# A change to a kernel

A Trainium2 kernel in raw Bass. Each change is traced through the code before it is run; then its result is given, and at the end why.

## The inputs

From the reference program:

~~~python
D_MODEL = 1024
BATCH = 1
SEQ = 256
DEPTH = 1
PLE_DIM = 256
HEAD_DIM = 64
D_MIX = D_MODEL
SB_HEADS = D_MIX // 2 // HEAD_DIM
RET_HEADS = D_MIX // 2 // HEAD_DIM
SB_WIDTH = SB_HEADS * HEAD_DIM
RET_WIDTH = RET_HEADS * HEAD_DIM
D_IN = 3 * SB_WIDTH + 4 * RET_WIDTH
Q_BLOCK = 128
RET_CHUNK = 128
ROPE_BASE = 10000.0
N_EXPERTS = 32
TOP_K = 4
D_EXPERT = D_MODEL
SWIGLU_LIMIT = 7.0
SWIGLU_ALPHA = 1.702
MOE_BLOCK = 128
EPS = 1e-6
GRID_W = 64
N_Q_HEADS = 8
N_KV_HEADS = 2
Q_PER_KV = N_Q_HEADS // N_KV_HEADS
ATTN_WIDTH = N_Q_HEADS * HEAD_DIM
KV_WIDTH = N_KV_HEADS * HEAD_DIM
ROPE_THETA = 10000.0
AXIAL_DIM = HEAD_DIM // 2
SSD_D_INNER = D_MODEL
SSD_HEADDIM = 64
SSD_HEADS = SSD_D_INNER // SSD_HEADDIM
SSD_GROUPS = 2
SSD_HEADS_PER_GROUP = SSD_HEADS // SSD_GROUPS
SSD_STATE = 128
CONV_K = 5
CHUNK = 128
CONV_CH = SSD_D_INNER + 2 * SSD_GROUPS * SSD_STATE
N_BRANCH = 2
D_FF = ((8 * D_MODEL // 3 + 255) // 256) * 256
D_IN_PROJ = sum(IN_SPLITS)
def setup_inputs(seed=0):
    out = dict(first_inputs(seed))
    for name, value in second_inputs(seed + 1).items():
        if name != "x":
            out[name + "_2"] = value
    return out
def setup_inputs(seed=0):
    import zlib
    import numpy as np
    out = dict(_drawn_inputs(seed))
    spreads = {}
    factors = {'sb_q_gain': 2.984,
     'b_up_gate': 4.549,
     'b_down': 5.169,
     'g_ple_norm': 8.0,
     'q_norm_2': 8.0,
     'k_norm_2': 8.0,
     'conv_b_2': 2.752}
    for name, (base, spread) in spreads.items():
        noise = np.random.default_rng([zlib.crc32(name.encode()), seed]).standard_normal(out[name].shape)
        drawn = base * np.exp(spread * noise) if base else spread * noise
        out[name] = __import__('jax').numpy.asarray(drawn.astype(out[name].dtype))
    for name, factor in factors.items():
        out[name] = (out[name] * factor).astype(out[name].dtype)
    return out
~~~

## The kernel

This version passes the check below. Parts that the changes do not touch are left out, as marked.

~~~python
from contextlib import ExitStack
import numpy as np
import concourse.bass as bass
from concourse import mybir
F32 = mybir.dt.float32
F32R = mybir.dt.float32r
I32 = mybir.dt.int32
U32 = mybir.dt.uint32
ALU = mybir.AluOpType
ACT = mybir.ActivationFunctionType
AX = mybir.AxisListType
P = 128
T = 256
NTB = T // P
D = 1024
KC = D // P
HD = 64
NH = 8
NSEG = 7
SEG_ORDER = (0, 1, 3, 2, 4, 5, 6)
E = 32
# ... lines 22 to 27 stand in the diff
SLOT = 2048
RING = 12
RAW = 6
BUF = 3
EXPERT_SLOT = (1, 2, 3, 4, 5, 0, 6, 7, 8, 9, 10, 11)
PER_EXPERT = 12
# ... lines 34 to 36 left out
C_ID = 0
# ... lines 38 to 41 left out
C_DM = C_SBM + 3 * P
C_SLOT = C_DM + NH * 2 * P
C_EXP = C_SLOT + PASSES * P
# ... lines 45 to 51 stand in the diff
NVEC = V_CB + CC
B_SBQ, B_SBK, B_RQ, B_RK, B_Q2, B_K2 = (i * HD for i in range(6))
B_GG = 6 * HD
# ... lines 55 to 66 left out
def constants():
    c = np.zeros((P, NCONST), np.float32)
    i = np.arange(P)
    row, col = i[:, None], i[None, :]
# ... lines 71 to 80 left out
    for h in range(NH):
        at = C_DM + h * 2 * P
# ... lines 83 to 85 left out
    for p in range(PASSES):
        c[:, C_SLOT + p * P:C_SLOT + (p + 1) * P] = CAP * p + col % CAP
# ... lines 88 to 90 left out
    inv = np.float32(10000.0) ** (-np.arange(0, half, 2, dtype=np.float32) / np.float32(half))
    for tb in range(NTB):
        t = tb * P + i
# ... lines 94 to 99 stand in the diff
    w_in, w_out, w_up, w_down_e = a["w_in"][0], a["w_out"][0], a["w_up_gate"][0], a["w_down"][0]
    w_in2 = a["w_in_2"][0]
    pieces, number = [], {}
# ... lines 103 to 116 left out
    before_experts = len(pieces)
# ... lines 118 to 145 left out
        before = sum(1 for k in keys if raw_slot(k) == s and number[k] <= number[key])
        return 16 * (before + (ROUNDS if number[key] >= late else 0))
    def slot_fills(s):
        return sum(1 for k in keys if number[k] < late and raw_slot(k) == s) if s < RAW else 0
    with ExitStack() as ctx:
        def sb(name, cols, dt=F32, parts=P):
            return ctx.enter_context(nc.sbuf_tensor(name, [parts, cols], dt))
        sems = {}
        def sem(name):
            return sems[name]
        names = ("consts consts_late vecs gains x_in0 x_in1 late_in post2_in w_used dve_step act_step vecT_ps vecT "
                 "rms xn xnT_ps xnT_high xnT w_high w_low yt_high ybT_high pT_high attT_high attn_out first_rows sb_z_read proj_sb head_sq head_sd "
# ... lines 158 to 164 stand in the diff
                 "xs_ps xs cb_ps cb z_sb abc e_sub e_exp w_ssd y_ssd y_mul mixed mixT_ps mixT_high mixT post1_in "
                 "post_sd x4 silu_f ffn_act out_stored done").split()
        for n in names:
            sems[n] = ctx.enter_context(nc.semaphore(n))
        landed = [ctx.enter_context(nc.semaphore(f"landed{s}")) for s in range(RING)]
        ring = sb("ring", RING * SLOT)
        cst = sb("cst", NCONST)
        bc = sb("bc", NBC)
        arena = sb("arena", 22 * 1024)
# ... lines 174 to 182 stand in the diff
        PS = ctx.enter_context(nc.psum_tensor("PS", [P, 8, 512], F32))
# ... lines 184 to 189 stand in the diff
        def t3(ap, b):
            return ap.rearrange("p (b n) -> p b n", b=b)
        def banks(b, n):
            return PS[:, b:b + n, :].rearrange("p b n -> p (b n)")
        def parts_at(name, byte, cols):
            return nc.alloc_sbuf_tensor_at(name, [P, cols], F32R, offset=byte)[:, :]
        def pair(name, at_high, at_low, cols):
            return (parts_at(name + "_h", arena_byte + 4 * at_high, cols), parts_at(name + "_l", arena_byte + 4 * at_low, cols))
        X = area(0, 2048)
        XN = area(2048, 2048)
        XNT = pair("XNT", 4096, 6144, 2048)
        PR = [area(8192 + 1024 * g, 1024) for g in range(NSEG)]
        QKT = [area(15360 + 1024 * (s % 2), 1024) for s in range(4)]
        YT = pair("YT", 17408, 8192, 2048)
        SBT = [area(19456 + 768 * j, 768) for j in range(4)]
        WR = area(19456, 3072)
        YB = PR[3]
# ... lines 207 to 230 stand in the diff
        QK = area(14384, 1280)
        VV = area(15664, 256)
        KD = area(15920, 512)
# ... lines 234 to 255 left out
        PROD = [area(20480 + 512 * j, 512) for j in range(2)]
# ... lines 257 to 259 left out
        def slot(s):
            return ring[:, s * SLOT:(s + 1) * SLOT]
# ... lines 262 to 269 left out
            def link(ins):
                n[0] += 1
                ins.then_inc(sem(name), 1)
                eng.wait_ge(sem(name), n[0])
            return link, n
        def bcast(ap, mid):
            return ap.unsqueeze(1).to_broadcast([ap.shape[0], mid, ap.shape[1]])
        def spread_last(ap, n):
            return ap.unsqueeze(2).to_broadcast([ap.shape[0], ap.shape[1], n])
# ... lines 279 to 289 left out
        def _(sp):
# ... lines 291 to 295 left out
            def fetch(key):
                src, chunks, width = pieces[number[key]]
                s = raw_slot(key)
                sp.dma_start(slot(s)[:, 0:chunks * width].rearrange("p (k n) -> p k n", k=chunks), src).then_inc(landed[s], 16)
            for tb in range(NTB):
                sp.dma_start(X[:, tb * D:(tb + 1) * D], a["x"][0, tb * P:(tb + 1) * P, :]).then_inc(sem(("x_in0", "x_in1")[tb]), 16)
# ... lines 302 to 305 left out
            for at, name in GAINS:
                n = a[name].shape[1]
                sp.dma_start(bc[:, at:at + n], a[name].to_broadcast([P, n])).then_inc(sem("gains"), 16)
            for key in keys[3:RAW]:
                load(key)
            sp.dma_start(cst[:, C_EARLY:], a["consts"][:, C_EARLY:]).then_inc(sem("consts_late"), 16)
            for key in keys[RAW:late]:
                load(key)
            def expert_load(e, j):
# ... lines 315 to 320 left out
                sp.dma_start(dst, src).then_inc(landed[EXPERT_SLOT[j]], 16)
            def expert_loads(e, turn):
                for j in range(PER_EXPERT):
                    sp.wait_ge(sem("w_used"), turn * PER_EXPERT + (before_experts - PER_EXPERT + j + 1))
                    expert_load(e, j)
            for j, s in enumerate(EXPERT_SLOT):
                if s < RAW:
                    sp.wait_ge(sem("w_low"), max(n for n in range(late) if n % RAW == s) + 1)
                else:
                    sp.wait_ge(sem("w_used"), before_experts)
# ... lines 331 to 341 left out
                            sp.wait_ge(sem("w_used"), (p * E + e) * PER_EXPERT + (before_experts + PER_EXPERT * (E + 1)))
                            sp.sem_inc(sem("pass_end"), 1)
                        with sp.Else():
                            sp.wait_ge(sem("w_used"), (p * E + e) * PER_EXPERT + (before_experts + PER_EXPERT * E))
# ... lines 346 to 350 left out
                    sp.wait_ge(sem("w_used"), before_experts + PER_EXPERT * (ROUNDS - 1) + j + 1)
# ... lines 352 to 354 left out
                    sp.wait_ge(sem("w_used"), before_experts + PER_EXPERT * (E - 1) + j + 1)
# ... lines 356 to 366 left out
        def _(pe):
# ... lines 368 to 411 left out
                ins.then_inc(sem("w_used"), 1)
# ... lines 413 to 421 left out
                ins.then_inc(sem("w_used"), 1)
# ... lines 423 to 429 left out
                ins.then_inc(sem("w_used"), 1)
# ... lines 431 to 442 left out
                ins.then_inc(sem("w_used"), 1)
            pe.wait_ge(sem("consts"), 16)
            pe.wait_ge(sem("xn"), 1)
# ... lines 446 to 449 left out
            def seg(g, half):
                at = SEG_ORDER.index(g)
                if half == 0 and at >= 2:
                    pe.wait_ge(sem("proj_sb"), at - 1)
# ... lines 454 to 547 left out
            m = t3(MASK, 2)
            nc.tensor.matmul(PS[:, 1, 0:E], cc(C_LT), m[:, 0, :], start=True, stop=True)
            nc.tensor.matmul(PS[:, 1, E:2 * E], cc(C_ONE), m[:, 0, :], start=True, stop=False)
            nc.tensor.matmul(PS[:, 1, E:2 * E], cc(C_LT), m[:, 1, :], start=False, stop=True)
            nc.tensor.matmul(PS[:, 1, 2 * E:3 * E], cc(C_ONE), m[:, 0, :], start=True, stop=False)
            nc.tensor.matmul(PS[:, 1, 2 * E:3 * E], cc(C_ONE), m[:, 1, :], start=False, stop=True).then_inc(sem("pos_ps"), 1)
            pe.wait_ge(sem("gates"), 1)
# ... lines 555 to 560 stand in the diff
                        ins = nc.tensor.matmul(PS[:, 6, c * CAP:(c + 1) * CAP], t3(XN, 2)[:, tb, c * P:(c + 1) * P],
                                               OH[:, tb * P:tb * P + CAP], start=tb == 0, stop=tb == 1)
                ins.then_inc(sem(sig), 1)
            def spread(sig):
# ... lines 565 to 582 stand in the diff
                ins.then_inc(sem(sig), 1)
            def down(turn):
                for j in range(4):
                    s = EXPERT_SLOT[KC + j]
                    pe.wait_ge(landed[s], turn * 16 + 16 * (slot_fills(s) + 1))
                    w = slot(s).rearrange("p (k n) -> p k n", k=2)
                    for k in range(2):
                        c = 2 * j + k
                        lhs = HTS[:, (c % 4) * P + CAP * (c // 4):(c % 4) * P + CAP * (c // 4) + CAP]
                        for n in range(2):
                            ins = nc.tensor.matmul(PS[64 * n:64 * n + 64, 7, :], lhs, w[:, k, n * 512:(n + 1) * 512],
                                                   start=c == 0, stop=c == KC - 1)
                    ins.then_inc(sem("w_used"), 1)
            def scatter(sig):
                for tb in range(NTB):
                    for n in range(2):
# ... lines 599 to 629 stand in the diff
                    with pe.Fori(0, E) as e:
                        more = pe.value_load(flag_i[0:1, bass.ds(p * E + e, 1)])
                        with pe.If(more > 0):
                            t = p * E + e
                            pe.wait_ge(sem("ov_onehot"), t + 1)
# ... lines 635 to 648 stand in the diff
                            pe.sem_inc(sem("ov_gathered"), 2)
                            pe.sem_inc(sem("ov_hT_ps"), 1)
                            pe.sem_inc(sem("scattered"), 1)
# ... lines 652 to 658 stand in the diff
            norm_T(2)
            takes("xnT", 8)
            for g in range(2):
# ... lines 662 to 679 left out
            ins.then_inc(sem("w_used"), 1)
# ... lines 681 to 833 left out
                ins.then_inc(sem("w_used"), 1)
        @block.scalar
        def _(act):
            link, _n = chain(act, "act_step")
            eps = cc(C_EPS, 1)
            act.dma_start(cst[:, 0:C_EARLY], a["consts"][:, 0:C_EARLY]).then_inc(sem("consts"), 16)
# ... lines 840 to 847 left out
            for at, rows, src in vec_rows:
                act.dma_start(VECS[at:at + rows, :], src).then_inc(sem("vecs"), 16)
# ... lines 850 to 854 left out
                        act.wait_ge(sem("w_used"), place[keys[m - BUF]] + 1)
                    split(m)
                    done_splits[0] += 1
            def split(m):
                key = keys[m]
                act.wait_ge(landed[raw_slot(key)], landed_by(key))
                nc.scalar.activation(HIGH[m % BUF][:, 0:size(key)], slot(raw_slot(key))[:, 0:size(key)], ACT.Copy).then_inc(sem("w_high"), 1)
# ... lines 862 to 884 left out
            def group_out(at):
                g = SEG_ORDER[at]
                split_to(2 * at + 4)
                act.wait_ge(sem("w_used"), place[("in", g, 1)] + 1)
                nc.scalar.activation(PR[g], banks(2 * (at % 2), 2), ACT.Silu if g == NSEG - 1 else ACT.Copy).then_inc(sem("proj_sb"), 1)
# ... lines 890 to 892 left out
            act.wait_ge(sem("vecT"), 1)
# ... lines 894 to 913 left out
            for b in range(4):
# ... lines 915 to 924 left out
                nc.scalar.activation(YT[0][:, b * 256:(b + 1) * 256], PS[:, 6, 0:256], ACT.Copy).then_inc(sem("yt_high"), 1)
                if b == 1:
                    head_sd(4, 16)
            head_sd(5, 16)
            split_to(before_experts - 1)
            for b in range(2):
# ... lines 931 to 940 stand in the diff
            act.wait_ge(sem("neg_max"), 1)
            for tb in range(NTB):
                nc.scalar.activation(EXM[:, tb * E:(tb + 1) * E], logit[:, tb * E:(tb + 1) * E], ACT.Exp,
                                     bias=stat[:, 4 + tb:5 + tb]).then_inc(sem("ex"), 1)
            act.wait_ge(sem("gT_ps"), 1)
            nc.scalar.activation(GTT, PS[0:E, 2, 0:256], ACT.Copy).then_inc(sem("gT"), 1)
            def sigmoid(sig_in, sig_out, value):
                act.wait_ge(sem(sig_in), value)
                nc.scalar.activation(SIG, GLU, ACT.Sigmoid, scale=1.702).then_inc(sem(sig_out), 1)
            with act.Fori(0, E) as e:
                sigmoid("glu", "sig", e + 1)
                act.wait_ge(sem("spread"), e + 1)
                nc.scalar.activation(SPT, PS[:, 7, 0:256], ACT.Copy).then_inc(sem("sT_slots"), 1)
                act.wait_ge(sem("hT_ps"), e + 1)
                nc.scalar.activation(HTS, PS[:, 6, :], ACT.Copy).then_inc(sem("hT"), 1)
            act.wait_ge(sem("flags"), 1)
            any_more = act.value_load(flag_i[0:1, 96:97])
            with act.If(any_more > 0):
                with act.Fori(0, PASSES - 1) as p:
                    with act.Fori(0, E) as e:
                        more = act.value_load(flag_i[0:1, bass.ds(p * E + e, 1)])
                        with act.If(more > 0):
                            t = p * E + e
                            act.wait_ge(sem("ov_gathered"), t * 2 + 2)
                            nc.scalar.activation(SPT, PS[:, 7, 0:256], ACT.Copy).then_inc(sem("sT_slots"), 1)
                            act.wait_ge(sem("sT_slots"), t + (E + 1))
                            sigmoid("ov_glu", "ov_sig", t + 1)
                            act.wait_ge(sem("ov_hT_ps"), t + 1)
                            nc.scalar.activation(HTS, PS[:, 6, :], ACT.Copy).then_inc(sem("ov_hT"), 1)
                            act.wait_ge(sem("ov_hT"), t + 1)
                            act.sem_inc(sem("pass_end"), 1)
                        with act.Else():
                            act.sem_inc(sem("sT_slots"), 1)
# ... lines 974 to 977 left out
                act.wait_ge(sem("w_used"), before_experts + PER_EXPERT * ROUNDS)
                for m in range(late, late + BUF):
                    split(m)
            with act.Else():
                for m in range(late, late + BUF):
                    act.wait_ge(sem("w_used"), before_experts + PER_EXPERT * (E - 1) + EXPERT_SLOT.index(RAW + m % BUF) + 1)
# ... lines 984 to 990 left out
            nc.scalar.activation(PT[0], PS[:, 6, :], ACT.Copy).then_inc(sem("pT_high"), 1)
            split_to(number[("ple_gate", 1, 1)] + 3)
            act.wait_ge(sem("w_used"), place[("ple_gate", 1, 1)] + 1)
# ... lines 994 to 998 left out
            act.wait_ge(sem("w_used"), place[("q", 0, 1)] + 1)
            nc.scalar.activation(t3(QK, 2)[:, :, 0:512], PS[:, 0:2, :], ACT.Copy).then_inc(sem("q_sb"), 1)
            split_to(number["kv"] + 3)
            act.wait_ge(sem("w_used"), place["kv"] + 1)
            kv = PS[:, 7, :].rearrange("p (b n) -> p b n", b=2)
            link(nc.scalar.activation(t3(QK, 2)[:, :, 512:640], kv[:, :, 0:P], ACT.Copy))
            nc.scalar.activation(t3(VV, 2), kv[:, :, P:256], ACT.Copy).then_inc(sem("kv_sb"), 1)
            head_sd(6, 20)
            split_to(number["dt"] + 3)
            act.wait_ge(sem("w_used"), place["dt"] + 1)
            nc.scalar.activation(DTT, PS[0:32, 6, 0:256], ACT.Copy).then_inc(sem("dtT"), 1)
            for c in range(6):
                split_to(number[("xbc", c)] + 3)
                act.wait_ge(sem("w_used"), place[("xbc", c)] + 1)
                nc.scalar.activation(UB[:, 2 * c:2 * c + 2, 2:258], PS[:, XBC_BANK[c], :].rearrange("p (c n) -> p c n", c=2),
                                     ACT.Copy).then_inc(sem("xbc_sb"), 1)
# ... lines 1015 to 1027 left out
            for u in range(4):
                act.wait_ge(sem("s_max"), u + 1)
                for i in range(4):
                    at = 60 + 4 * u + 2 * (i % 2) + i // 2
# ... lines 1032 to 1036 left out
                nc.scalar.activation(PTS, banks(2, 2), ACT.Copy).then_inc(sem("pT2"), 1)
# ... lines 1038 to 1040 left out
                act.wait_ge(sem("w_used"), place[("gates", u, 1)] + 1)
                nc.scalar.activation(gates4[:, :, u * 512:(u + 1) * 512], PS[:, 6:8, :], ACT.Sigmoid).then_inc(sem("gate2"), 1)
            act.wait_ge(sem("xs_ps"), 1)
            nc.scalar.activation(XS, banks(0, 4), ACT.Copy).then_inc(sem("xs"), 1)
# ... lines 1045 to 1057 left out
                    act.wait_ge(sem("w_used"), place[("z", g, 1)] + 1)
# ... lines 1059 to 1076 left out
                        act.wait_ge(sem("w_used"), place[key] + 1)
# ... lines 1078 to 1087 left out
                act.wait_ge(sem("w_used"), place[("gate", j)] + 1)
# ... lines 1089 to 1094 left out
        def _(dve):
            link, count = chain(dve, "dve_step")
            V = nc.vector
            tt, ts, stt = V.tensor_tensor, V.tensor_scalar, V.scalar_tensor_tensor
# ... lines 1099 to 1102 left out
                    ts(dst[:, tb * D:(tb + 1) * D], src[:, tb * D:(tb + 1) * D], stat[:, 6 + tb:7 + tb], None, ALU.mult).then_inc(sem("xn"), 1)
            def low(out, value, high):
                return tt(out, value, high.bitcast(F32), ALU.subtract)
            def norm_evac(i, gain):
                for b in range(4):
                    dve.wait_ge(sem("xnT_high"), 4 * i + b + 1)
                    for c in (2 * b, 2 * b + 1):
                        cols = slice(c * 256, (c + 1) * 256)
# ... lines 1111 to 1137 left out
            V.tensor_copy(vecT[:, :], PS[:, 0, 0:NVEC]).then_inc(sem("vecT"), 1)
            dve.wait_ge(sem("vecT"), 1)
# ... lines 1140 to 1150 left out
            ts(ang, ang, PI_IN, -PI_IN, ALU.min, ALU.max).then_inc(sem("trig_r"), 1)
# ... lines 1152 to 1159 left out
            def qkT_evac(i, bank):
                dve.wait_ge(sem("qkT_ps"), i + 1)
                V.tensor_copy(QKT[i], banks(bank, 2)).then_inc(sem("qkT"), 1)
# ... lines 1163 to 1184 left out
            def yt_low(b):
                dve.wait_ge(sem("yt_high"), b + 1)
                cols = slice(b * 256, (b + 1) * 256)
                low(YT[1][:, cols], PS[:, 6, 0:256], YT[0][:, cols]).then_inc(sem("yt"), 1)
            for b in range(4):
# ... lines 1190 to 1199 left out
                dve.wait_ge(sem("dve_step"), count[0])
                stt(t3_, z, HD ** -0.5, t1, ALU.mult, ALU.subtract).then_inc(sem("sb_z_read"), 1)
# ... lines 1202 to 1205 left out
                tt(t3_, t3_, tail, ALU.add).then_inc(sem("sb_t"), 1)
# ... lines 1207 to 1209 left out
                stt(t3_, t3_, -1.0, sbm, ALU.mult, ALU.mult).then_inc(sem("sb_w"), 1)
# ... lines 1211 to 1229 left out
            V.reduce_sum(stat[:, 8:24], heads(TMP), AX.X).then_inc(sem("head_sq"), 1)
# ... lines 1231 to 1237 left out
            for b in range(2):
                dve.wait_ge(sem("ybT_high"), b + 1)
                cols = slice(1024 + b * 512, 1536 + b * 512)
                low(YT[1][:, cols], PS[:, 6 + b, :], YT[0][:, cols]).then_inc(sem("ybT"), 1)
            for tb, (name, n) in enumerate((("first_rows", 1), ("w_used", place[("out", 1, 1)] + 1))):
                dve.wait_ge(sem(name), n)
                x = X[:, tb * D:(tb + 1) * D]
                tt(x, x, banks(2 * tb, 2), ALU.add).then_inc(sem("x1"), 1)
# ... lines 1246 to 1251 stand in the diff
                lg = logit[:, tb * E:(tb + 1) * E]
                tv = top_v[:, tb * 8:(tb + 1) * 8]
                link(V.max(tv, lg))
                link(V.max_index(top_i[:, tb * 8:(tb + 1) * 8], tv, lg))
                ts(stat[:, 4 + tb:5 + tb], tv[:, 0:1], -1.0, None, ALU.mult).then_inc(sem("neg_max") if tb else sem("dve_step"), 1)
# ... lines 1257 to 1269 left out
                        link(ins)
            dve.wait_ge(sem("ex"), 2)
            link(tt(EXM, EXM, MASK, ALU.mult))
# ... lines 1273 to 1278 stand in the diff
            link(V.memset(slot_of[:, :], -1.0))
            link(stt(s3[:, :, 0:E], PS[:, 1, 0:64].rearrange("p (b e) -> p b e", b=2), 1.0, t3(MASK, 2), ALU.add, ALU.mult))
            link(ts(s3[:, :, 0:E], s3[:, :, 0:E], 1.0, None, ALU.subtract))
            for p in range(PASSES - 1):
                link(ts(flag_f[0:1, p * E:(p + 1) * E], PS[0:1, 1, 64:96], float(CAP * (p + 1)), None, ALU.is_gt))
            link(V.reduce_max(flag_f[0:1, 96:97], flag_f[0:1, 0:E], AX.X))
# ... lines 1285 to 1327 stand in the diff
            with dve.If(any_more > 0):
                with dve.Fori(0, PASSES - 1) as p:
                    with dve.Fori(0, E) as e:
# ... lines 1331 to 1342 stand in the diff
                            dve.wait_ge(sem("w_used"), t * PER_EXPERT + (before_experts + KC + PER_EXPERT * E))
                            ts(GLU, PS[:, 4, :], 7.0, None, ALU.min).then_inc(sem("ov_glu"), 1)
                            ts(LIN, PS[:, 5, :], 7.0, -7.0, ALU.min, ALU.max).then_inc(sem("dve_step"), 1)
                            dve.wait_ge(sem("dve_step"), t * 2 + (start + 1))
                            stt(LIN, LIN, 1.0, GLU, ALU.add, ALU.mult).then_inc(sem("dve_step"), 1)
                            dve.wait_ge(sem("dve_step"), t * 2 + (start + 2))
                            dve.wait_ge(sem("ov_sig"), t + 1)
                            tt(HH, LIN, SIG, ALU.mult).then_inc(sem("ov_h"), 1)
                            dve.wait_ge(sem("w_used"), t * PER_EXPERT + (before_experts + PER_EXPERT * (E + 1)))
                            V.tensor_copy(YS, PS[:, 7, :]).then_inc(sem("ov_y"), 1)
                            dve.wait_ge(sem("ov_y"), t + 1)
                            dve.sem_inc(sem("pass_end"), 1)
                        with dve.Else():
                            for s in ("ov_onehot", "ov_x", "ov_glu", "ov_h", "ov_y"):
                                dve.sem_inc(sem(s), 1)
                            dve.sem_inc(sem("dve_step"), 2)
                        dve.nop()
                dve.nop()
# ... lines 1361 to 1367 stand in the diff
            dve.wait_ge(sem("x2"), 2)
            norm(2)
            norm_evac(2, V_PLE)
            dve.wait_ge(sem("pT_high"), 1)
            low(PT[1], PS[:, 6, :], PT[0]).then_inc(sem("pT"), 1)
            dve.wait_ge(sem("ple_gate"), 1)
            for tb, (name, n) in enumerate((("first_rows", 2), ("w_used", place["ple_proj"] + 1))):
# ... lines 1375 to 1377 left out
                tt(x, x, sg, ALU.add).then_inc(sem("x3"), 1)
# ... lines 1379 to 1383 left out
            def conv(pair):
                dve.wait_ge(sem("xbc_sb"), pair + 1)
                last = {}
                for k in range(CONVK):
                    for c in (2 * pair, 2 * pair + 1):
# ... lines 1389 to 1391 left out
                        else:
                            dve.wait_ge(sem("dve_step"), last[c])
                            ins = stt(XBT[:, c, :], UB[:, c, k:k + 256], w, XBT[:, c, :], ALU.mult, ALU.add)
                        if k < CONVK - 1:
                            ins.then_inc(sem("dve_step"), 1)
# ... lines 1397 to 1409 left out
            tt(t3(DT, 2), PS[:, 6, 256:320].rearrange("p (b n) -> p b n", b=2), bcast(bc[:, B_DTB:B_DTB + 32], 2), ALU.add).then_inc(sem("dt_abs"), 1)
            for tb in range(NTB):
                for i in range(2):
                    x = qk4[:, tb, :, 32 * i:32 * i + 32]
                    at = tb * 32 + 16 * i
# ... lines 1415 to 1427 left out
            stt(DT, DT, 0.0, DTA, ALU.max, ALU.add).then_inc(sem("dt_sp"), 1)
            dve.wait_ge(sem("dt_sp"), 1)
            stt(t3(ADT, 2), t3(DT, 2), -1.0, bcast(AEX, 2), ALU.mult, ALU.mult).then_inc(sem("adt"), 1)
            conv(3)
            dve.wait_ge(sem("qk2T_ps"), 1)
            V.tensor_copy(QT, banks(6, 2)).then_inc(sem("qk2T"), 1)
            dve.wait_ge(sem("qk2T_ps"), 2)
            V.tensor_copy(KT, PS[:, 2, :]).then_inc(sem("qk2T"), 1)
            for u in range(4):
                dve.wait_ge(sem("s_ps"), u + 1)
                link(V.reduce_max(stat[:, 102:106], PS[:, 0:2, :].rearrange("p b (i n) -> p (b i) n", i=2), AX.X))
                ts(stat[:, 60 + 4 * u:64 + 4 * u], stat[:, 102:106], -(HD ** -0.5), None, ALU.mult).then_inc(sem("s_max"), 1)
# ... lines 1440 to 1449 left out
            tt(heads(ATT), PS[:, 4:6, :].rearrange("p b (h d) -> p (b h) d", d=HD), spread_last(stat[:, 80:96], HD), ALU.mult).then_inc(sem("att"), 1)
            dve.wait_ge(sem("attT_high"), 1)
            low(ATTT[1], banks(4, 2), ATTT[0]).then_inc(sem("attT"), 1)
# ... lines 1453 to 1505 left out
            for g in range(2):
                dve.wait_ge(sem("w_used"), place[("attn_proj", g)] + 1)
                part = g4[:, :, g * 512:(g + 1) * 512]
# ... lines 1509 to 1516 left out
            for b in range(4):
                dve.wait_ge(sem("mixT_high"), b + 1)
                cols = slice(b * 512, (b + 1) * 512)
# ... lines 1520 to 1533 left out
            for j in range(FC // 2):
                dve.wait_ge(sem("w_used"), place[("up", j)] + 1)
                dve.wait_ge(sem("silu_f"), j + 1)
                cols, prod = slice(j * 512, (j + 1) * 512), PROD[j % 2]
# ... lines 1538 to 1546 left out
                    pool.wait_ge(sem("w_used"), before_experts + PER_EXPERT * ROUNDS)
# ... lines 1548 to 1572 left out
~~~

## The check

Each version is built for the chip and then run in the instruction-level simulator with its race detector on. The run must end, and the outputs must be finite and agree with the reference within bounds. A version can fail by a data race, a semaphore race, a deadlock, NaN or inf, wrong values, a read of memory that it has not written, or a refusal by the build. The simulator fills memory that was never written with NaN and refuses most reads of bytes that still belong to an earlier tile.

## Change 1, to the kernel above

~~~diff
--- before.py
+++ after.py
@@ -22,6 +22,9 @@
 TOPK = 4
 CAP = 64
 PASSES = T // CAP
+GROUP = 4
+NGROUP = E // GROUP
+PAD = E + 2 * GROUP
 DFF = 2816
 FC = DFF // P
 EPS = 1e-6
@@ -45,7 +48,8 @@
 C_FRQ = C_EXP + E
 C_COS = C_FRQ + HD // 2
 C_SIN = C_COS + 2 * 32
-NCONST = C_SIN + 2 * 32
+C_WHICH = C_SIN + 2 * 32
+NCONST = C_WHICH + E + 2
 V_MIX, V_FFN, V_PLE, V_SSD, V_N1, V_N2 = (i * KC for i in range(6))
 V_CW = 6 * KC
 V_CB = V_CW + CONVK * CC
@@ -94,6 +98,7 @@
         ang = np.concatenate([(t // 64)[:, None].astype(np.float32) * inv, (t % 64)[:, None].astype(np.float32) * inv], 1)
         c[:, C_COS + tb * 32:C_COS + (tb + 1) * 32] = np.cos(ang)
         c[:, C_SIN + tb * 32:C_SIN + (tb + 1) * 32] = np.sin(ang)
+    c[:, C_WHICH:C_WHICH + E] = row % E == col[:, 0:E]
     c[:, C_EPS:C_EARLY] = EPS
     return c
 def build_program(nc, a, out):
@@ -158,7 +163,7 @@
                  "qkT_ps qkT sb_z sb_a sb_l sb_m sb_tail sb_t sb_e sb_w sb_pv yt trig_r trig "
                  "ret_qk ret_s ret_w ret_y yb ybT_ps ybT x1 "
                  "logitT logit_ps neg_max ex mask pos_ps flags gates gT_ps gT "
-                 "onehot weighted sel gathered spread x_slots glu sig h_done hT_ps hT sT_slots y_slots scattered "
+                 "xn_high xn_low bias_high bias_low onehot weighted sel gathered spread x_slots glu sig h_done hT_ps hT sT_slots y_slots scattered "
                  "ov_onehot ov_gathered ov_x ov_glu ov_sig ov_h ov_hT_ps ov_hT ov_y pass_end "
                  "x2 pT_ps pT ple_gate x3 xbc_sb dtT dt_ps dt_abs dt_sp a_exp adt cum_ps cum_done kv_sb q_sb conv silu_c "
                  "qk2 qk2T_ps qk2T s_ps s_max p_exp pT2_ps pT2 o_ps att attT_ps attT gate2 "
@@ -174,9 +179,8 @@
         vecT = sb("vecT", NVEC)
         rope = sb("rope", 128)
         stat = sb("stat", 128)
-        slot_of = sb("slot_of", 2 * (E + 1))
-        gate_of = sb("gate_of", 2 * (E + 1))
-        flag_i = sb("flag_i", 100, I32, 1)
+        slot_of = sb("slot_of", 2 * PAD)
+        gate_of = sb("gate_of", 2 * PAD)
         pos_i = sb("pos_i", 2, I32)
         top_i = sb("top_i", 16, U32)
         top_v = sb("top_v", 16)
@@ -184,6 +188,7 @@
         arena_byte, ring_byte = nc.lookup_mloc(arena).addr, nc.lookup_mloc(ring).addr
         def cc(at, n=P, parts=P):
             return cst[0:parts, at:at + n]
+        flag_i = nc.alloc_sbuf_tensor_at("flag_i", [1, 100], I32, offset=arena_byte + 4 * 13184)
         ident = cc(C_ID)
         def area(at, n, parts=P):
             return arena[0:parts, at:at + n]
@@ -207,24 +212,27 @@
         VECS = area(19456, P, NVEC)
         TMP = area(2048, 1024)
         ROT = [area(3072 + 256 * j, 256) for j in range(4)]
-        BUP = area(8192, 2048, E)
-        BDN = area(10240, 1024, E)
-        XG = area(11264, 512)
-        SPT = area(11776, 256)
-        GLU, SIG, LIN, HH = (area(12032 + 512 * j, 512) for j in range(4))
-        HTS = area(14080, 512)
-        YS = area(14592, 512)
-        OH = area(15104, 256)
-        OHG = area(15360, 256)
-        SEL = area(15616, 64, E)
-        GTT = area(15744, 256, E)
-        EXM = area(16000, 64)
-        MASK = area(16064, 64)
-        logit = area(16128, 64)
-        LGT = area(19456, 256, E)
-        flag_f = area(16192, 100, 1)
-        PIN = area(16384, 512)
-        PT = pair("PT", 16896, 17408, 512)
+        XNH, XNL = pair("XNS", 8192, 10240, 2048)
+        XG = [area(4096 + 2048 * j, 2048) for j in range(2)]
+        BUR = area(12288, 1024)
+        BUP = parts_at("BUP", arena_byte + 4 * 13312, 1024)
+        BDN = area(14336, 1024, E)
+        GLU, SIG, LIN, HH = (area(15360 + 512 * j, 512) for j in range(4))
+        HTS = area(17408, 512)
+        YS = area(17920, 512)
+        SPT = area(18432, 256)
+        OH4 = parts_at("OH4", arena_byte + 4 * 18688, 2 * GROUP * CAP)
+        OH = area(12288, 256)
+        OHG = area(19712, 256)
+        SEL = parts_at("SEL", arena_byte + 4 * 19968, P)
+        GTT = area(20096, 256, E)
+        EXM = area(20352, 64)
+        MASK = area(20416, 64)
+        logit = area(20480, 64)
+        LGT = area(20544, 256, E)
+        flag_f = area(20800, 100, 1)
+        PIN = area(20992, 512)
+        PT = pair("PT", 21504, 22016, 512)
         SG = area(8192, 2048)
         UB = area(8192, CC * 260).rearrange("p (c n) -> p c n", c=CC)
         XBT = area(11312, CC * 256).rearrange("p (c n) -> p c n", c=CC)
@@ -555,6 +563,14 @@
             for tb in range(NTB):
                 ins = nc.tensor.transpose(PS[0:E, 2, tb * P:(tb + 1) * P], t3(gate_of[:, :], 2)[:, tb, 0:E], ident)
             ins.then_inc(sem("gT_ps"), 1)
+            def gather_round(q):
+                for c in (2 * q, 2 * q + 1):
+                    for tb in range(NTB):
+                        for part in (XNH, XNL):
+                            ins = nc.tensor.matmul(PS[:, 6, (c % 2) * 256:(c % 2) * 256 + 256], part[:, tb * D + c * P:tb * D + (c + 1) * P],
+                                                   OH4[:, tb * 256:(tb + 1) * 256],
+                                                   start=(tb, part is XNH) == (0, True), stop=(tb, part is XNL) == (1, True))
+                ins.then_inc(sem("gathered"), 1)
             def gather(sig):
                 for c in range(KC):
                     for tb in range(NTB):
@@ -565,18 +581,18 @@
                 for tb in range(NTB):
                     ins = nc.tensor.transpose(PS[:, 7, tb * P:(tb + 1) * P], OHG[:, tb * P:(tb + 1) * P], ident)
                 ins.then_inc(sem(sig), 1)
-            def up(turn):
+            def up_bias():
+                for k in range(2):
+                    nc.tensor.matmul(PS[:, 4 + k, :], SEL, BUP[:, k * 512:(k + 1) * 512], start=True, stop=False,
+                                     skip_group_check=True)
+            def up_chunk(turn, c, x):
+                s = EXPERT_SLOT[c]
+                pe.wait_ge(landed[s], turn * 16 + 16 * (slot_fills(s) + 1))
+                w = slot(s)
                 for n in range(4):
-                    nc.tensor.matmul(PS[64 * (n % 2):64 * (n % 2) + 64, 4 + n // 2, :], SEL, BUP[:, n * 512:(n + 1) * 512],
-                                     start=True, stop=False)
-                for c in range(KC):
-                    s = EXPERT_SLOT[c]
-                    pe.wait_ge(landed[s], turn * 16 + 16 * (slot_fills(s) + 1))
-                    w = slot(s)
-                    for n in range(4):
-                        ins = nc.tensor.matmul(PS[64 * (n % 2):64 * (n % 2) + 64, 4 + n // 2, :], XG[:, c * CAP:(c + 1) * CAP],
-                                               w[:, n * 512:(n + 1) * 512], start=False, stop=c == KC - 1)
-                    ins.then_inc(sem("w_used"), 1)
+                    ins = nc.tensor.matmul(PS[64 * (n % 2):64 * (n % 2) + 64, 4 + n // 2, :], x,
+                                           w[:, n * 512:(n + 1) * 512], start=False, stop=c == KC - 1, skip_group_check=True)
+                ins.then_inc(sem("w_used"), 1)
             def h_transposes(sig):
                 for j in range(4):
                     ins = nc.tensor.transpose(PS[:, 6, j * P:(j + 1) * P], HH[:, j * P:(j + 1) * P], ident)
@@ -599,31 +615,45 @@
                         ins = nc.tensor.matmul(PS[:, 2 * tb + n, :], SPT[64 * n:64 * n + 64, tb * P:(tb + 1) * P],
                                                YS[64 * n:64 * n + 64, :], start=False, stop=False, skip_group_check=True)
                 ins.then_inc(sem(sig), 1)
+            pe.wait_ge(sem("xn_low"), 2)
             pe.wait_ge(sem("onehot"), 1)
-            gather("gathered")
+            for q in range(4):
+                if q:
+                    pe.wait_ge(sem("x_slots"), q)
+                gather_round(q)
             pe.wait_ge(sem("gT"), 1)
             pe.wait_ge(sem("flags"), 1)
-            pe.wait_ge(sem("late_in"), 48)
+            pe.wait_ge(sem("late_in"), 96)
+            pe.wait_ge(sem("bias_low"), 2)
             for tb in range(NTB):
                 for n in range(2):
                     nc.tensor.matmul(PS[:, 2 * tb + n, :], GTT[:, tb * P:(tb + 1) * P], BDN[:, n * 512:(n + 1) * 512],
                                      start=True, stop=False, skip_group_check=True)
-            with pe.Fori(0, E) as e:
-                pe.wait_ge(sem("x_slots"), e + 1)
-                pe.wait_ge(sem("sel"), e + 1)
-                up(e)
-                pe.wait_ge(sem("weighted"), e + 1)
-                spread("spread")
-                pe.wait_ge(sem("onehot"), e + 2)
-                gather("gathered")
-                pe.wait_ge(sem("h_done"), e + 1)
-                pe.wait_ge(sem("x_slots"), e + 2)
-                h_transposes("hT_ps")
-                pe.wait_ge(sem("sT_slots"), e + 1)
-                pe.wait_ge(sem("hT"), e + 1)
-                down(e)
-                pe.wait_ge(sem("y_slots"), e + 1)
-                scatter("scattered")
+            with pe.Fori(0, NGROUP // 2) as i:
+                for u in range(2 * GROUP):
+                    q, x = u % GROUP, XG[u // GROUP]
+                    e = i * (2 * GROUP) + u
+                    pe.wait_ge(sem("sel"), e + 1)
+                    up_bias()
+                    for c in range(KC):
+                        if q == 0 and c in (0, 6):
+                            pe.wait_ge(sem("x_slots"), e + (3 if c == 0 else 4))
+                        up_chunk(e, c, x[:, c * 256 + q * CAP:c * 256 + (q + 1) * CAP])
+                    pe.wait_ge(sem("y_slots"), e + 1)
+                    scatter("scattered")
+                    pe.wait_ge(sem("weighted"), e + 1)
+                    spread("spread")
+                    pe.wait_ge(sem("h_done"), e + 1)
+                    pe.wait_ge(sem("x_slots"), e + 4)
+                    h_transposes("hT_ps")
+                    pe.wait_ge(sem("sT_slots"), e + 1)
+                    pe.wait_ge(sem("hT"), e + 1)
+                    down(e)
+                    if q == 0:
+                        pe.wait_ge(sem("onehot"), i * 2 + (u // GROUP + 2))
+                    gather_round(q)
+            pe.wait_ge(sem("y_slots"), E + 1)
+            scatter("scattered")
             any_more = pe.value_load(flag_i[0:1, 96:97])
             with pe.If(any_more > 0):
                 with pe.Fori(0, PASSES - 1) as p:
@@ -635,14 +665,16 @@
                             gather("ov_gathered")
                             spread("ov_gathered")
                             pe.wait_ge(sem("ov_x"), t + 1)
-                            up(t + E)
+                            up_bias()
+                            for c in range(KC):
+                                up_chunk(t + E, c, XG[0][:, c * CAP:(c + 1) * CAP])
                             pe.wait_ge(sem("ov_h"), t + 1)
                             h_transposes("ov_hT_ps")
                             pe.wait_ge(sem("ov_hT"), t + 1)
                             down(t + E)
                             pe.wait_ge(sem("ov_y"), t + 1)
                             scatter("scattered")
-                            pe.wait_ge(sem("scattered"), t + (E + 1))
+                            pe.wait_ge(sem("scattered"), t + (E + 2))
                             pe.sem_inc(sem("pass_end"), 1)
                         with pe.Else():
                             pe.sem_inc(sem("w_used"), PER_EXPERT)
@@ -652,7 +684,7 @@
                         pe.nop()
                 pe.nop()
             with pe.Else():
-                pe.wait_ge(sem("scattered"), E)
+                pe.wait_ge(sem("scattered"), E + 1)
                 pe.sem_inc(sem("w_used"), PER_EXPERT * (PASSES - 1) * E)
                 pe.sem_inc(sem("scattered"), (PASSES - 1) * E)
             pe.nop()
@@ -931,10 +963,19 @@
                 act.wait_ge(sem("ybT_ps"), b + 1)
                 nc.scalar.activation(YT[0][:, 1024 + b * 512:1536 + b * 512], PS[:, 6 + b, :], ACT.Copy).then_inc(sem("ybT_high"), 1)
             norm(1, "x1")
-            act.dma_start(BUP, a["b_up_gate"][0]).then_inc(sem("late_in"), 16)
+            up_rows = a["b_up_gate"][0].rearrange("e (k h n) -> h e k n", k=2, h=2)
+            for h in range(2):
+                for part in range(2):
+                    at = 64 * h + 32 * part
+                    act.dma_start(BUR[at:at + E, :].rearrange("e (k n) -> e k n", k=2), up_rows[h]).then_inc(sem("late_in"), 16)
             act.dma_start(BDN, a["b_down"][0]).then_inc(sem("late_in"), 16)
             act.dma_start(t3(PIN, 2), a["p"][0][0].rearrange("(b p) d -> p b d", p=P)).then_inc(sem("late_in"), 16)
             norm_evac(1, V_FFN)
+            for tb in range(NTB):
+                act.wait_ge(sem("xn"), 2 + tb + 1)
+                nc.scalar.activation(XNH[:, tb * D:(tb + 1) * D], XN[:, tb * D:(tb + 1) * D], ACT.Copy).then_inc(sem("xn_high"), 1)
+            act.wait_ge(sem("late_in"), 96)
+            nc.scalar.activation(BUP, BUR, ACT.Copy).then_inc(sem("bias_high"), 1)
             act.wait_ge(sem("w_used"), place["router"] + 1)
             nc.scalar.activation(LGT, PS[0:E, 0, 0:256], ACT.Copy).then_inc(sem("logitT"), 1)
             load_table(ACT.Exp)
@@ -1246,6 +1287,10 @@
             dve.wait_ge(sem("x1"), 2)
             norm(1)
             norm_evac(1, V_FFN)
+            for tb in range(NTB):
+                dve.wait_ge(sem("xn_high"), tb + 1)
+                cols = slice(tb * D, (tb + 1) * D)
+                low(XNL[:, cols], XN[:, cols], XNH[:, cols]).then_inc(sem("xn_low"), 1)
             dve.wait_ge(sem("logit_ps"), 1)
             link(tt(t3(logit, 2), PS[:, 0, 256:320].rearrange("p (b e) -> p b e", b=2), bcast(bc[:, B_RT:B_RT + E], 2), ALU.add))
             for tb in range(NTB):
@@ -1273,6 +1318,12 @@
             link(V.reduce_sum(stat[:, 8:10], t3(EXM, 2), AX.X))
             link(V.reciprocal(stat[:, 8:10], stat[:, 8:10]))
             g3, s3 = t3(gate_of[:, :], 2), t3(slot_of[:, :], 2)
+            dve.wait_ge(sem("bias_high"), 1)
+            for at in (32, 96):
+                low(BUP[at:at + E, :], BUR[at:at + E, :], BUP[at:at + E, :]).then_inc(sem("bias_low"), 1)
+            link(V.memset(SPT, 0.0))
+            link(V.memset(SEL, 0.0))
+            V.memset(YS, 0.0).then_inc(sem("y_slots"), 1)
             link(V.memset(gate_of[:, :], 0.0))
             tt(g3[:, :, 0:E], t3(EXM, 2), spread_last(stat[:, 8:10], E), ALU.mult).then_inc(sem("gates"), 1)
             dve.wait_ge(sem("pos_ps"), 1)
@@ -1285,43 +1336,56 @@
             V.tensor_copy(flag_i[0:1, 0:97], flag_f[0:1, 0:97]).then_inc(sem("flags"), 1)
             dve.wait_ge(sem("flags"), 1)
             dve.wait_ge(sem("gates"), 1)
-            def one_hot(e, tb, slots, weighted):
-                at = bass.ds(e + tb * (E + 1), 1) if not isinstance(e, int) else slice(e + tb * (E + 1), e + tb * (E + 1) + 1)
-                if weighted:
-                    return ts(OHG[:, tb * P:(tb + 1) * P], slots, slot_of[:, at], gate_of[:, at], ALU.is_equal, ALU.mult)
-                return ts(OH[:, tb * P:(tb + 1) * P], slots, slot_of[:, at], None, ALU.is_equal)
+            def column(of, e, tb):
+                at = bass.ds(e + tb * PAD, 1) if not isinstance(e, int) else slice(e + tb * PAD, e + tb * PAD + 1)
+                return of[:, at]
+            def one_hot(e, tb, slots):
+                return ts(OH[:, tb * P:(tb + 1) * P], slots, column(slot_of, e, tb), None, ALU.is_equal)
+            def one_hot_weighted(e, tb, slots):
+                return ts(OHG[:, tb * P:(tb + 1) * P], slots, column(slot_of, e, tb), column(gate_of, e, tb), ALU.is_equal, ALU.mult)
+            def group_one_hots(e0):
+                for tb in range(NTB):
+                    at = bass.ds(e0 + tb * PAD, GROUP) if not isinstance(e0, int) else slice(e0 + tb * PAD, e0 + tb * PAD + GROUP)
+                    ins = tt(OH4[:, tb * 256:(tb + 1) * 256].rearrange("p (g s) -> p g s", g=GROUP), bcast(cc(C_SLOT, CAP), GROUP),
+                             spread_last(slot_of[:, at], CAP), ALU.is_equal)
+                ins.then_inc(sem("onehot"), 1)
             def select(e):
-                at = bass.ds(e + C_ID, 1) if not isinstance(e, int) else slice(C_ID + e, C_ID + e + 1)
-                return V.tensor_copy(SEL, cst[0:E, at].to_broadcast([E, CAP]))
-            gain_cols = spread_last(vecT[:, V_FFN:V_FFN + KC], CAP)
+                at = bass.ds(e + C_WHICH, 1) if not isinstance(e, int) else slice(C_WHICH + e, C_WHICH + e + 1)
+                V.tensor_copy(SEL[0:CAP, 0:CAP], cst[0:CAP, at].to_broadcast([CAP, CAP]))
+                return V.tensor_copy(SEL[CAP:P, CAP:P], cst[CAP:P, at].to_broadcast([CAP, CAP]))
+            def group_round_out(x, q):
+                tt(x[:, q * 512:(q + 1) * 512].rearrange("p (c s) -> p c s", c=2), PS[:, 6, :].rearrange("p (c s) -> p c s", c=2),
+                   spread_last(vecT[:, V_FFN + 2 * q:V_FFN + 2 * q + 2], 256), ALU.mult).then_inc(sem("x_slots"), 1)
             def gathered_out(sig):
-                tt(XG.rearrange("p (c s) -> p c s", c=KC), PS[:, 6, :].rearrange("p (c s) -> p c s", c=KC), gain_cols,
-                   ALU.mult).then_inc(sem(sig), 1)
+                tt(XG[0][:, 0:512].rearrange("p (c s) -> p c s", c=KC), PS[:, 6, :].rearrange("p (c s) -> p c s", c=KC),
+                   spread_last(vecT[:, V_FFN:V_FFN + KC], CAP), ALU.mult).then_inc(sem(sig), 1)
             slots0 = cc(C_SLOT)
-            one_hot(0, 0, slots0, False)
-            one_hot(0, 1, slots0, False).then_inc(sem("onehot"), 1)
+            group_one_hots(0)
             select(0).then_inc(sem("sel"), 1)
-            dve.wait_ge(sem("gathered"), 1)
-            gathered_out("x_slots")
+            for q in range(4):
+                dve.wait_ge(sem("gathered"), q + 1)
+                group_round_out(XG[0], q)
             start = count[0]
-            with dve.Fori(0, E) as e:
-                one_hot(e + 1, 0, slots0, False)
-                one_hot(e + 1, 1, slots0, False).then_inc(sem("onehot"), 1)
-                one_hot(e, 0, slots0, True)
-                one_hot(e, 1, slots0, True).then_inc(sem("weighted"), 1)
-                dve.wait_ge(sem("w_used"), e * PER_EXPERT + (before_experts + KC))
-                ts(GLU, PS[:, 4, :], 7.0, None, ALU.min).then_inc(sem("glu"), 1)
-                ts(LIN, PS[:, 5, :], 7.0, -7.0, ALU.min, ALU.max).then_inc(sem("dve_step"), 1)
-                dve.wait_ge(sem("dve_step"), e * 2 + (start + 1))
-                stt(LIN, LIN, 1.0, GLU, ALU.add, ALU.mult).then_inc(sem("dve_step"), 1)
-                dve.wait_ge(sem("dve_step"), e * 2 + (start + 2))
-                dve.wait_ge(sem("sig"), e + 1)
-                tt(HH, LIN, SIG, ALU.mult).then_inc(sem("h_done"), 1)
-                select(e + 1).then_inc(sem("sel"), 1)
-                dve.wait_ge(sem("gathered"), e + 2)
-                gathered_out("x_slots")
-                dve.wait_ge(sem("w_used"), e * PER_EXPERT + (before_experts + PER_EXPERT))
-                V.tensor_copy(YS, PS[:, 7, :]).then_inc(sem("y_slots"), 1)
+            with dve.Fori(0, NGROUP // 2) as i:
+                for u in range(2 * GROUP):
+                    q, e = u % GROUP, i * (2 * GROUP) + u
+                    if q == 0:
+                        group_one_hots(e + GROUP)
+                    one_hot_weighted(e, 0, slots0)
+                    one_hot_weighted(e, 1, slots0).then_inc(sem("weighted"), 1)
+                    dve.wait_ge(sem("w_used"), e * PER_EXPERT + (before_experts + KC))
+                    ts(GLU, PS[:, 4, :], 7.0, None, ALU.min).then_inc(sem("glu"), 1)
+                    ts(LIN, PS[:, 5, :], 7.0, -7.0, ALU.min, ALU.max).then_inc(sem("dve_step"), 1)
+                    dve.wait_ge(sem("dve_step"), e * 2 + (start + 1))
+                    stt(LIN, LIN, 1.0, GLU, ALU.add, ALU.mult).then_inc(sem("dve_step"), 1)
+                    dve.wait_ge(sem("dve_step"), e * 2 + (start + 2))
+                    dve.wait_ge(sem("sig"), e + 1)
+                    tt(HH, LIN, SIG, ALU.mult).then_inc(sem("h_done"), 1)
+                    select(e + 1).then_inc(sem("sel"), 1)
+                    dve.wait_ge(sem("w_used"), e * PER_EXPERT + (before_experts + PER_EXPERT))
+                    V.tensor_copy(YS, PS[:, 7, :]).then_inc(sem("y_slots"), 1)
+                    dve.wait_ge(sem("gathered"), e + (GROUP + 1))
+                    group_round_out(XG[(u // GROUP + 1) % 2], q)
             count[0] = start + 2 * E
             any_more = dve.value_load(flag_i[0:1, 96:97])
             start = count[0]
@@ -1331,12 +1395,12 @@
                         more = dve.value_load(flag_i[0:1, bass.ds(p * E + e, 1)])
                         with dve.If(more > 0):
                             t = p * E + e
-                            dve.wait_ge(sem("scattered"), t + E)
+                            dve.wait_ge(sem("scattered"), t + (E + 1))
                             slots = cst[:, bass.ds(p * P + (C_SLOT + P), P)]
-                            one_hot(e, 0, slots, False)
-                            one_hot(e, 1, slots, False)
-                            one_hot(e, 0, slots, True)
-                            one_hot(e, 1, slots, True)
+                            one_hot(e, 0, slots)
+                            one_hot(e, 1, slots)
+                            one_hot_weighted(e, 0, slots)
+                            one_hot_weighted(e, 1, slots)
                             select(e).then_inc(sem("ov_onehot"), 1)
                             dve.wait_ge(sem("ov_gathered"), t * 2 + 2)
                             gathered_out("ov_x")
@@ -1361,7 +1425,7 @@
             with dve.Else():
                 dve.sem_inc(sem("dve_step"), 2 * (PASSES - 1) * E)
             count[0] = start + 2 * (PASSES - 1) * E
-            dve.wait_ge(sem("scattered"), E + (PASSES - 1) * E)
+            dve.wait_ge(sem("scattered"), E + 1 + (PASSES - 1) * E)
             for tb in range(NTB):
                 x = X[:, tb * D:(tb + 1) * D]
                 tt(x, x, banks(2 * tb, 2), ALU.add).then_inc(sem("x2"), 1)
~~~

### Trace

1. The diff in order.
   - New constants are GROUP=4, NGROUP=8, PAD=40 and C_WHICH with E+2 columns.
   - New semaphores are xn_high, xn_low, bias_high and bias_low.
   - slot_of and gate_of widen to 80 columns. flag_i moves to arena word 13184.
   - Expert buffers are laid out anew: XNH/XNL, two XG, BUR, BUP, OH4, a 128-wide SEL, and PIN and PT moved.
   - PE gets gather_round (bank 6), up_bias (banks 4 and 5) and up_chunk. Scatter is delayed by one expert, with one extra at the end.
   - Overflow thresholds on "scattered" shift by one.
   - ACT gets split bias DMAs, the XNH copies and the BUP copy.
   - DVE gets XNL, the bias low half, memsets, group one-hots, a new select and per-round evacuation.

2. Arena layout in words.
   - The extents are XG 4096-8192, XNS 8192-12288, BUR 12288-13312, BUP 13312-14336, BDN 14336-15360, GLU..HH 15360-17408, HTS to 17920, YS to 18432, SPT to 18688 and OH4 to 19200.
   - Then OHG 19712-19968, SEL to 20096, GTT to 20352, EXM, MASK and logit to 20544, LGT to 20800, flag_f to 20900, PIN 20992-21504 and PT 21504-22528.
   - The arena is 22528 words, so the last one ends exactly at the edge. The only overlaps inside the phase are OH and flag_i on BUR.

3. Does flag_i or OH destroy bias rows still needed? flag_i is partition 0, words 13184-13283, inside BUR. It is written by `V.tensor_copy(flag_i[0:1, 0:97]` after DVE passed `dve.wait_ge(sem("bias_high"), 1)`, and that increment follows ACT's read of BUR. The low halves read BUR rows 32-63 and 96-127 only, earlier on DVE. OH (12288-12543) is first written in overflow and does not reach 13184. No conflict remains.

4. Old tenants. XNH lies on YT's low half, read by the output projection. ACT writes it after `act.wait_ge(sem("xn"), 2 + tb + 1)`. Those increments come from norm(1), after the x1 adds, the second of which waits for w_used of ("out",1,1). HTS, YS and SPT lie on YT's high half under the same cover. XG lies on XNT; its first write follows DVE's wait on logit_ps, which comes after the router. PIN lies in the old SBT/WR range, and its DMA is issued after norm(1, "x1"). Areas on lines 234-255 are not printed.

5. Bias contents. Source column n*512 with n = 2k+h goes to bank 4+k, half h. `"e (k h n) -> h e k n"` with k=2, h=2 gives that. Rows 64h+32part+e hold expert e in both parts; ACT rounds all 128 rows, and DVE turns rows 32 and 96 into BUR minus high. The start partitions are quadrant starts and both inputs share one. SEL is block diagonal, with `row % E == e` choosing a high and a low row per half. Every row of BUR is written: DMAs are 4+1+1 = 6, giving late_in 96, as waited. select(32) reads a zero column inside E+2.

6. Is the bias start sound in PSUM? `start=True` on all 128 partitions of banks 4 and 5 sets the bits; later chunks with start=False add. As the PSUM page of the Trainium skill states, matmuls without first_mm add where the bit is set. For e, PE waits sel ≥ e+1; select(e) follows DVE's reads of banks 4 and 5 for e-1: LIN by dve_step, GLU through sig. SEL's overwrite by select(e+1) follows w_used at before_experts+12e+8, which follows up_bias(e).

7. gather_round. For each c there are four matmuls (tb × high/low), with start at (0, XNH) and stop at (1, XNL), N=256, at column 0 or 256 of bank 6. The second chunk's start clears bits only after the first chunk has finished accumulating. XNH, XNL and OH4 are all F32R. The low half restores what rounding removed. PE waits xn_low 2 beforehand.

8. x_slots, gathered and bank 6. The prologue yields 4 of each.
   - e=0: up waits 3, then 4 at c=6; transposes wait 4; gather_round(0) makes gathered 5; DVE waits e+5 = 5 and makes x_slots 5.
   - e=4: waits 7 (rounds 0-2 of group 1), then 8 for chunks 6 and 7; all met by trips 0-3.
   - e=31: transposes wait 35 = 4+31; gathered reaches 36.
   
   h_transposes therefore never meets an unread gather, and gather_round follows hT ≥ e+1, so ACT has read bank 6.

9. XG parity. Trips u=0-3 read XG[0] and write XG[1]; u=4-7 do the reverse; i=1 starts on XG[0] again. The first write to XG[1] at e=8 follows w_used for e=8, after PE's reads at e=7. Columns c*256+64q match the [c, 256] layout of `group_round_out`.

10. One-hots. onehot is 1 before the loop; e=0 raises it to 2 and PE waits i*2+2 = 2; e=4 waits 3; e=28 (i=3, u=4) waits 9 and DVE has made 1+8 = 9. OH4 is rewritten at e=4 after DVE waited gathered 8, the last read of the old group. The last group reads columns 32-35 < 40, filled with -1, so its one-hots are zeros and not stale. The slots C_SLOT 0-63 and the shapes [128,4,64] agree.

11. Delayed scatter. DVE's YS memset gives y_slots 1; SPT is zeroed earlier with a link wait. Trip 0 adds 0·0 to banks 0-3, already started by the GTT matmuls. At trip e, YS holds e-1 (y_slots e+1) and SPT holds e-1, because ACT's copy waits for spread e+1, issued after the scatter. Matmuls complete in order, so the copy cannot overtake. Bank 7 is free for spread by the same y_slots wait and for down by sT_slots e+1. The final wait is 33 = 1+32.

12. Is there a cycle? DVE issues onehot and weighted first, then waits for up. PE runs up, scatter and spread, then waits h_done, for which DVE needs sig, and ACT gives sig before waiting spread. DVE's later waits for down and gathered need hT and sT_slots, both from ACT. Nothing waits backward. ACT's BUP copy waits only for DMAs and xn, both independent of bias_high.

13. Overflow. scattered is 33 after the loop; DVE waits t+33, PE t+34, the Else arm waits 33, and the final wait is 33+96 = 129. XG[0][:, c*64...] matches `gathered_out`; select is repeated there, and banks 6 and 7 were drained. w_used still gains 8+4 per expert.

14. Build questions. The memset of SEL writes 0.0 into an F32R tensor, and SEL and BUP make an fp32r matmul mixed with fp32 ones in one bank; the Trainium skill does not say anything against either. SBUF growth is small: 112 bytes for two tables and 136 for constants, against flag_i removed. GpSimd's work and hidden users of "late_in" or "scattered" are not printed.

15. Weighing. No printed line leads to a failure. The riskiest new access is the first scatter from SPT and YS before any expert has produced them; `V.memset(YS, 0.0).then_inc(sem("y_slots"), 1)` after the linked memset of SPT closes it. Next is flag_i inside BUR, closed by the bias_high wait. The remaining doubt is the hidden areas around PIN and PT and the F32R memset. The forecast is that the version should pass.

Verdict before the run: it passes the check (chance of passing: 80 in 100).

### Result

The version was refused by the build.

~~~text
AssertionError: memset: ap has dtype dt.float32r, which MEMSET cannot write (the compiler back end fails NEFF generation with NCC_IXCG864, an ISA check); memset a float32 bitcast of the access pattern instead, ap.bitcast(dt.float32), which fills it with the constant's float32 bits (a float32r matmul truncates the low 12 mantissa bits of whatever the tile holds)
  line 1634, in kernel: build_program(nc, aps, out)
  line 1135, in build_program: @block.vector
  line 1325, in _: link(V.memset(SEL, 0.0))
~~~

## Trying a fix

The message says that MEMSET cannot write an access pattern of dtype float32r, and its line 1325 is `link(V.memset(SEL, 0.0))`. The change set this off twice over: it made `SEL` a `parts_at` buffer, which is allocated as `F32R`, and it added the memset that clears the blocks `select` never writes. The zeros are needed, because `up_bias` multiplies all 128 rows and columns of `SEL`. The repair must therefore keep the clearing and give the memset a float32 view of the same bytes; zero has the same bits either way. Keeping `SEL` itself as `F32R` leaves the pair of `SEL` and `BUP` in one dtype for the matmul. The neighbouring memsets write `SPT`, `YS`, `gate_of` and `slot_of`, whose allocations are float32, so no other printed memset has the slip.

~~~diff
--- before.py
+++ after.py
@@ -1323,5 +1323,5 @@
                 low(BUP[at:at + E, :], BUR[at:at + E, :], BUP[at:at + E, :]).then_inc(sem("bias_low"), 1)
             link(V.memset(SPT, 0.0))
-            link(V.memset(SEL, 0.0))
+            link(V.memset(SEL.bitcast(F32), 0.0))
             V.memset(YS, 0.0).then_inc(sem("y_slots"), 1)
             link(V.memset(gate_of[:, :], 0.0))
~~~

The memset now names a float32 pattern over the same 128 columns, a view that `low` already takes of other `F32R` buffers, so this refusal should go. Counts, waits and space do not change. The remaining risk is a later fault that the refusal hid: a rule on how a float32r matmul operand is produced, the mixed dtypes accumulating in banks 4 and 5, or an unprinted user of the moved arena areas. Most of the ordering recounts cleanly, which favours a pass. Chance of passing: 77 in 100.

The patched version passed the check.

The run confirms that the memset of `SEL` was the only fault the check finds; the patched version was not run on a chip. The patch cures the fault for the check: the same 128 columns are still cleared, in float32 form. It adds no order and gives up no part of the change. The risks that the forecast listed, such as the mixed dtypes in banks 4 and 5, drew no objection.

## Why change 1 failed

The rule that decides the case comes from the build's message: a memset may not write a float32r access pattern and can be given a float32 bitcast of it instead. Before the change, `SEL` was `area(15616, 64, E)`, a slice of the float32 arena, written by one `V.tensor_copy` over its whole extent. It had no blocks to clear and no memset.

On a chip. The build refuses this version, so no program exists and nothing reaches a chip.

The trace in hindsight. Step 14 went wrong. It says that "The memset of SEL writes 0.0 into an F32R tensor" and then dismisses the point because it knew of no rule against it. The right suspicion was closed without a reason from the code. Step 15 kept it only as a doubt and said that "No printed line leads to a failure", which the printed line `link(V.memset(SEL, 0.0))` refutes.

The printed code showed what set this line apart. Every other memset printed in the diff acts on a float32 tile. The writes to float32r tiles in the diff are activations, copies and `tensor_tensor` results. The helper `low` also bitcasts its float32r input with `high.bitcast(F32)`.

Step 9 has a slip too. It puts the first write to `XG[1]` at e=8, but `group_round_out(XG[(u // GROUP + 1) % 2], q)` already writes it at e=0. The write at e=8 is the first rewrite after PE's reads in trips 4 to 7, and the `w_used` wait covers that one. The slip hides no fault.

To carry over. When a change makes a buffer float32r, or adds a write to one that already is, check each instruction that writes it for whether it may write that dtype. A memset may not, and a float32 bitcast of the access pattern serves instead.
